# A change to a kernel

A Trainium2 kernel in Tile for eight cores. Each change is traced through the code before it is run; then its result is given, and at the end why.

## The inputs

From the reference program:

~~~python
D_MODEL = 1024
BATCH = 1
SEQ = 1024
DEPTH = 1
EPS = 1e-6
POOL_WINDOWS = (2, 4, 8, 16)
N_POOL_GROUPS = len(POOL_WINDOWS)
POOL_WIDTH = D_MODEL // 2
POOL_GC = POOL_WIDTH // N_POOL_GROUPS
HEAD_DIM = 64
N_Q_HEADS = (D_MODEL // 2) // HEAD_DIM
N_KV_HEADS = 2
GROUP = N_Q_HEADS // N_KV_HEADS
ATTN_WIDTH = N_Q_HEADS * HEAD_DIM
KV_WIDTH = N_KV_HEADS * HEAD_DIM
WINDOW = 128
BLOCK = 128
NEG_INF = -1e30
ROPE_THETA = 500000.0
ROT_DIM = HEAD_DIM // 4
N_BRANCHES = 2
GATE_WIDTH = N_BRANCHES * D_MODEL
IN_SPLITS = (POOL_WIDTH, POOL_WIDTH + ATTN_WIDTH, POOL_WIDTH + ATTN_WIDTH + KV_WIDTH,
             POOL_WIDTH + ATTN_WIDTH + 2 * KV_WIDTH)
IN_WIDTH = POOL_WIDTH + ATTN_WIDTH + 2 * KV_WIDTH + GATE_WIDTH
D_FF = 4 * D_MODEL
kernel_name = "hybrid_pool_swa_sink_gated_block"
_drawn_inputs = setup_float32
def setup_float32(seed: int = 0) -> dict:
    key = jax.random.key(0)
    ks = jax.random.split(key, 16)
    nrm = jax.random.normal
    f32 = jnp.float32
    def gain(k):
        return 1.0 + 0.1 * nrm(k, (DEPTH, D_MODEL), f32)
    return {
        "x": nrm(ks[0], (BATCH, SEQ, D_MODEL), f32),
        "g_mix_pre": gain(ks[1]),
        "w_in": nrm(ks[2], (DEPTH, D_MODEL, IN_WIDTH), f32) * D_MODEL ** -0.5,
        "b_in": 0.02 * nrm(ks[3], (DEPTH, IN_WIDTH), f32),
        "w_pool": nrm(ks[4], (DEPTH, N_POOL_GROUPS, POOL_GC, POOL_GC), f32) * POOL_GC ** -0.5,
        "pool_scale": 1.0 + 0.1 * nrm(ks[5], (DEPTH, POOL_WIDTH), f32),
        "attn_sinks": 0.5 * nrm(ks[6], (DEPTH, N_Q_HEADS), f32),
        "w_branch_pool": nrm(ks[7], (DEPTH, POOL_WIDTH, D_MODEL), f32) * POOL_WIDTH ** -0.5,
        "w_branch_attn": nrm(ks[8], (DEPTH, ATTN_WIDTH, D_MODEL), f32) * ATTN_WIDTH ** -0.5,
        "w_out": nrm(ks[9], (DEPTH, D_MODEL, D_MODEL), f32) * D_MODEL ** -0.5,
        "g_mix_post": gain(ks[10]),
        "g_mlp_pre": gain(ks[11]),
        "w_up": nrm(ks[12], (DEPTH, D_MODEL, D_FF), f32) * D_MODEL ** -0.5,
        "w_down": nrm(ks[13], (DEPTH, D_FF, D_MODEL), f32) * D_FF ** -0.5,
        "g_mlp_post": gain(ks[14]),
    }
def setup_float32(seed=0):
    import zlib
    import numpy as np
    out = dict(_drawn_inputs(seed))
    spreads = {}
    factors = {'b_in': 3.3, 'attn_sinks': 8.0}
    for name, (base, spread) in spreads.items():
        noise = np.random.default_rng([zlib.crc32(name.encode()), seed]).standard_normal(out[name].shape)
        drawn = base * np.exp(spread * noise) if base else spread * noise
        out[name] = __import__('jax').numpy.asarray(drawn.astype(out[name].dtype))
    for name, factor in factors.items():
        out[name] = (out[name] * factor).astype(out[name].dtype)
    return out
def setup_inputs():
    return {k: jnp.asarray(v).astype(jnp.bfloat16) for k, v in setup_float32(0).items()}
~~~

## The kernel

This version passes the check below. Lines that stand in the diff are not repeated here, as marked.

~~~python
import numpy as np
import ml_dtypes
from concourse import mybir
import concourse.bass as bass
from concourse.libnrt import logical_to_physical_core_id, get_dma_mask_from_physical, PhysicalAddress
BF = mybir.dt.bfloat16
# ... lines 7 to 13 stand in the diff
def input_shard_spec():
    return {
        "x": (None, ("core_a", "core_b", "hbm"), None),
        "w_up": (None, None, "hbm"),
        "w_down": (None, "hbm", None),
    }
def _tables():
    pos = np.arange(1024, dtype=np.float32)
    inv = np.float32(500000.0) ** (-np.arange(0, 16, 2, dtype=np.float32) / np.float32(16))
    ang = pos[:, None] * inv[None, :].astype(np.float32)
    c, s = np.cos(ang), np.sin(ang)
    rope = np.concatenate([c, c, -s, s], axis=1).astype(np.float32)
# ... lines 26 to 38 stand in the diff
            so = core * 128 + src
            own = ((so[:, None] <= t[None, :]) & (so[:, None] > t[None, :] - w)) / cnt[None, :]
# ... lines 41 to 48 stand in the diff
    ph = logical_to_physical_core_id(lg, arm.node_id_4 & 1, trn_type="TRN2")
    pa = PhysicalAddress.from_phys(ph)
    return pa, get_dma_mask_from_physical(arm.pa.phys, ph)
def _first8(mask):
    bits = [e for e in range(16) if mask >> e & 1][-8:]
    return sum(1 << e for e in bits)
def kernel(tc, ins, outs):
# ... lines 56 to 65 stand in the diff
        tc.tile_pool(name="ps", bufs=8, space=bass.MemoryType.PSUM) as psp,
    ):
        def bank(dt=F32):
            n = 512 if dt == F32 else 1024
# ... lines 70 to 189 stand in the diff
            S16 = rope[:, 16:32].unsqueeze(1)
            def rotary(dst, src, nh, nm):
                ta = T(f"ra{nm}", [128, nh, 16], F32)
                tb_ = T(f"rb{nm}", [128, nh, 16], F32)
                nc.vector.tensor_tensor(ta[:], src[:, :, 0:16], C16.to_broadcast([128, nh, 16]), op=ALU.mult)
                nc.vector.tensor_tensor(tb_[:, :, 0:8], src[:, :, 8:16], S16[:, :, 0:8].to_broadcast([128, nh, 8]), op=ALU.mult)
                nc.vector.tensor_tensor(tb_[:, :, 8:16], src[:, :, 0:8], S16[:, :, 8:16].to_broadcast([128, nh, 8]), op=ALU.mult)
                for d_ in dst:
                    nc.vector.tensor_tensor(d_, ta[:], tb_[:], op=ALU.add)
            kvb = proj(wkv, 256, 1024)
            kd = T("kd", [128, 2, 2, 64])
            ksrc = kvb[:, 0:128].rearrange("p (h d) -> p h d", h=2)
            for dup in range(2):
# ... lines 203 to 245 stand in the diff
            den = T("den", [128, 8], F32)
            esk = T("esk", [128, 8], F32)
# ... lines 248 to 278 stand in the diff
                    for c in range(2):
                        h = h2 * 2 + i
# ... lines 281 to 286 stand in the diff
                vs = 256 + (h // 4) * 64
                o = ob[lo:lo + 64, (h // 2) * 128:(h // 2) * 128 + 128]
                nc.tensor.matmul(o, lhsT=prevh[:, vs:vs + 64], rhs=pT[:, h, 0, :], start=True, stop=False)
# ... lines 290 to 379 stand in the diff
~~~

## The check

Each version is built for the chip and then run in the instruction-level simulator with its race detector on. The run must end, and the outputs must be finite and agree with the reference within bounds. A version can fail by a data race, a semaphore race, a deadlock, NaN or inf, wrong values, a read of memory that it has not written, or a refusal by the build. The simulator fills memory that was never written with NaN and refuses most reads of bytes that still belong to an earlier tile. Tile gives a tile its slot at its first write; tiles of one tag take their slots in the order in which the code first writes them, while other ready work may be reordered; a deadlock over slots is found when the kernel is built.

## Change 1, to the kernel above

~~~diff
--- before.py
+++ after.py
@@ -7,7 +7,6 @@
 F32 = mybir.dt.float32
 ALU = mybir.AluOpType
 ACTF = mybir.ActivationFunctionType
-PE = mybir.EngineType.PE
 D = 1024
 EPS = 1e-6
 NEG = -1e30
@@ -26,13 +25,12 @@
     q = np.arange(128)[:, None]
     k = np.arange(128)[None, :]
     m_own = np.where(k <= q, 0.0, NEG)
-    tab = np.zeros((8, 128, 1408), dtype=np.float32)
+    tab = np.zeros((8, 128, 1280), dtype=np.float32)
     src = np.arange(128)
     for core in range(8):
         m_prev = np.where((k > q) & (core > 0), 0.0, NEG)
         tab[core, :, 0:128] = m_prev
         tab[core, :, 128:256] = m_own
-        tab[core, :, 256:384] = np.eye(128)
         for g, w in enumerate((2, 4, 8, 16)):
             t = core * 128 + np.arange(128)
             cnt = np.minimum(t + 1, w).astype(np.float32)
@@ -41,8 +39,8 @@
             own = own - np.eye(128)
             sp = so - 128
             prev = ((sp[:, None] > t[None, :] - w) & (sp[:, None] >= 0)) / cnt[None, :]
-            tab[core, :, 384 + g * 128:512 + g * 128] = own
-            tab[core, :, 896 + g * 128:1024 + g * 128] = prev
+            tab[core, :, 256 + g * 128:384 + g * 128] = own
+            tab[core, :, 768 + g * 128:896 + g * 128] = prev
     return rope, tab.astype(ml_dtypes.bfloat16)
 def _peer(arm, rank):
     lg = arm.logical - arm.logical % 8 + rank
@@ -56,10 +54,11 @@
     nc = tc.nc
     out = outs[0]
     G = [list(range(8))]
+    POOL, SP, PE = mybir.EngineType.Pool, mybir.EngineType.SP, mybir.EngineType.PE
     rope_np, tab_np = _tables()
     rope_d = nc.inline_tensor(rope_np, name="rope_tab")
     tab_d = nc.inline_tensor(tab_np, name="core_tab")
-    pid = nc.sync.partition_id()
+    id_d = nc.inline_tensor(np.eye(128).astype(ml_dtypes.bfloat16), name="ident_tab")
     with (
         tc.tile_pool(name="w", bufs=1) as wp,
         tc.tile_pool(name="a", bufs=1) as ap,
@@ -70,120 +69,144 @@
             return psp.tile([128, n], dt, name="bank", tag="bank")
         def T(name, shape, dt=BF):
             return ap.tile(shape, dt, name=name)
+        issued = []
+        def load(dst, src, depth=3):
+            d = nc.sync.dma_start(out=dst, in_=src)
+            if len(issued) >= depth:
+                tc.add_manual_dep(d.ins, issued[-depth].ins.name, mybir.DependencyInfo(mybir.DependencyClass.Sync, mybir.DependencyReason.DATA), reason="pace")
+            issued.append(d)
         xs = T("xs", [128, D])
-        nc.sync.dma_start(out=xs[:], in_=ins["x"][0, :, :])
+        ident = T("ident", [128, 128])
+        load(xs[:], ins["x"][0, :, :])
+        load(ident[:], id_d[:, :])
+        nhalf = T("nhalf", [128, 1], F32)
+        nc.vector.memset(nhalf[:], -0.5)
+        warm = T("warm", [128, 1], F32)
+        nc.scalar.activation(warm[:], nhalf[:], ACTF.Exp)
         win = ins["w_in"][0].rearrange("(k p) c -> p k c", p=128)
         wkv = wp.tile([128, 8, 256], BF, name="wkv")
-        nc.sync.dma_start(out=wkv[:], in_=win[:, :, 1024:1280])
-        tab = T("tab", [128, 1408])
-        rope = T("rope", [128, 32], F32)
-        nc.sync.dma_start(out=tab[:], in_=tab_d[:][bass.ds(pid, 1), :, :].rearrange("a p c -> p (a c)"))
-        nc.sync.dma_start(out=rope[:], in_=rope_d[:][bass.ds(pid * 128, 128), :])
+        load(wkv[:], win[:, :, 1024:1280])
         vecs = T("vecs", [128, 128])
         brow = T("brow", [128, 1280])
-        nc.gpsimd.memset(brow[:], 0.0)
-        nc.gpsimd.memset(vecs[:], 0.0)
-        nc.scalar.dma_start(out=vecs[0:8, :], in_=ins["g_mix_pre"][0].rearrange("(k p) -> k p", p=128))
-        nc.scalar.dma_start(out=vecs[8:24, :], in_=ins["b_in"][0, 1280:3328].rearrange("(k p) -> k p", p=128))
-        nc.scalar.dma_start(out=vecs[24:32, :], in_=ins["g_mlp_pre"][0].rearrange("(k p) -> k p", p=128))
-        nc.scalar.dma_start(out=vecs[32:36, :], in_=ins["pool_scale"][0].rearrange("(k p) -> k p", p=128))
-        nc.scalar.dma_start(out=brow[0:1, :], in_=ins["b_in"][0:1, 0:1280])
+        e0 = T("e0", [128, 128])
+        nc.vector.memset(vecs[:], 0.0)
+        nc.vector.memset(brow[:], 0.0)
+        nc.vector.memset(e0[:], 0.0)
+        nc.vector.memset(e0[0:1, :], 1.0)
+        nc.gpsimd.dma_start(out=vecs[0:8, :], in_=ins["g_mix_pre"][0].rearrange("(k p) -> k p", p=128))
+        nc.gpsimd.dma_start(out=vecs[16:20, :], in_=ins["pool_scale"][0].rearrange("(k p) -> k p", p=128))
+        nc.gpsimd.dma_start(out=brow[0:1, :], in_=ins["b_in"][0:1, 0:1280])
         sink = T("sink", [128, 8])
-        nc.scalar.dma_start(out=sink[:], in_=ins["attn_sinks"][0:1, :].partition_broadcast(128) if False else ins["attn_sinks"][0].partition_broadcast(128))
+        nc.gpsimd.dma_start(out=sink[:], in_=ins["attn_sinks"][0].partition_broadcast(128))
+        pid = nc.sync.partition_id()
+        hb = pid % 2
+        rope = T("rope", [128, 32], F32)
+        load(rope[:], rope_d[:][bass.ds(pid * 128, 128), :])
+        bgrow = T("bgrow", [8, 128])
+        load(bgrow[:], ins["b_in"][0].rearrange("(k p) -> k p", p=128)[bass.ds(hb * 8 + 10, 8), :])
         wu = wp.tile([128, 8, 512], BF, name="wu", tag="wu")
-        nc.sync.dma_start(out=wu[:], in_=win[:, :, 0:512])
+        for i in range(2):
+            load(wu[:, 4 * i:4 * i + 4, :], win[:, 4 * i:4 * i + 4, 0:512])
         wq = wp.tile([128, 8, 512], BF, name="wq", tag="wq")
-        nc.sync.dma_start(out=wq[:], in_=win[:, :, 512:1024])
+        for i in range(2):
+            load(wq[:, 4 * i:4 * i + 4, :], win[:, 4 * i:4 * i + 4, 512:1024])
+        tab = T("tab", [128, 1280])
+        wg = wp.tile([128, 8, 1024], BF, name="wg")
+        for i in range(4):
+            load(wg[:, :, 256 * i:256 * i + 256], win[:, :, bass.ds(hb * 1024 + 1280 + 256 * i, 256)])
+            if i == 0:
+                load(tab[:], tab_d[:][bass.ds(pid, 1), :, :].rearrange("a p c -> p (a c)"))
         wpool = wp.tile([128, 4, 128], BF, name="wpool")
-        nc.sync.dma_start(out=wpool[:], in_=ins["w_pool"][0].rearrange("g c d -> c g d"))
-        wg = []
+        load(wpool[:], ins["w_pool"][0].rearrange("g c d -> c g d"))
+        wbp = wp.tile([128, 4, 1024], BF, name="wbp")
+        wba = wp.tile([128, 4, 1024], BF, name="wba")
+        for t, nm in ((wbp, "w_branch_pool"), (wba, "w_branch_attn")):
+            for i in range(2):
+                load(t[:, :, 512 * i:512 * i + 512], ins[nm][0].rearrange("(k p) c -> p k c", p=128)[:, :, 512 * i:512 * i + 512])
+        gpost = T("gpost", [128, D])
+        load(gpost[:], ins["g_mix_post"][0].partition_broadcast(128))
+        gmlp = T("gmlp", [128, D])
+        load(gmlp[:], ins["g_mlp_pre"][0].partition_broadcast(128))
+        wo = wp.tile([128, 8, 1024], BF, name="wo")
         for i in range(4):
-            t = wp.tile([128, 8, 512], BF, name=f"wg{i}", tag=f"big{i}")
-            nc.sync.dma_start(out=t[:], in_=win[:, :, 1280 + 512 * i:1792 + 512 * i])
-            wg.append(t)
-        wbp = wp.tile([128, 4, 1024], BF, name="wbp")
-        nc.sync.dma_start(out=wbp[:], in_=ins["w_branch_pool"][0].rearrange("(k p) c -> p k c", p=128))
-        wba = wp.tile([128, 4, 1024], BF, name="wba")
-        nc.sync.dma_start(out=wba[:], in_=ins["w_branch_attn"][0].rearrange("(k p) c -> p k c", p=128))
-        wo = wp.tile([128, 8, 1024], BF, name="wo")
-        for i in range(2):
-            nc.sync.dma_start(out=wo[:, 4 * i:4 * i + 4, :], in_=ins["w_out"][0].rearrange("(k p) c -> p k c", p=128)[:, 4 * i:4 * i + 4, :])
-        gpost = T("gpost", [128, D])
-        nc.sync.dma_start(out=gpost[:], in_=ins["g_mix_post"][0].partition_broadcast(128))
+            load(wo[:, 2 * i:2 * i + 2, :], ins["w_out"][0].rearrange("(k p) c -> p k c", p=128)[:, 2 * i:2 * i + 2, :])
         wup = []
-        for i in range(4):
-            t = wp.tile([128, 8, 512], BF, name=f"wup{i}")
-            nc.sync.dma_start(out=t[:], in_=ins["w_up"][0].rearrange("(k p) c -> p k c", p=128)[:, :, 512 * i:512 * i + 512])
+        for i in range(8):
+            t = wp.tile([128, 8, 256], BF, name=f"wup{i}")
+            load(t[:], ins["w_up"][0].rearrange("(k p) c -> p k c", p=128)[:, :, 256 * i:256 * i + 256])
             wup.append(t)
         gfin = T("gfin", [128, D])
-        nc.sync.dma_start(out=gfin[:], in_=ins["g_mlp_post"][0].partition_broadcast(128))
+        load(gfin[:], ins["g_mlp_post"][0].partition_broadcast(128))
         wdn = []
-        for i in range(4):
-            t = wp.tile([128, 4, 1024], BF, name=f"wdn{i}", tag=f"big{i}")
-            nc.sync.dma_start(out=t[:], in_=ins["w_down"][0].rearrange("(k p) c -> p k c", p=128)[:, 4 * i:4 * i + 4, :])
+        for i in range(8):
+            t = wp.tile([128, 2, 1024], BF, name=f"wdn{i}")
+            load(t[:], ins["w_down"][0].rearrange("(k p) c -> p k c", p=128)[:, 2 * i:2 * i + 2, :])
             wdn.append(t)
         mask = tab[:, 0:256]
-        ident = tab[:, 256:384]
-        band_o = tab[:, 384:896].rearrange("p (g r) -> p g r", g=4)
-        band_p = tab[:, 896:1408].rearrange("p (g r) -> p g r", g=4)
-        e0 = T("e0", [128, 128])
-        nc.gpsimd.memset(e0[:], 0.0)
-        nc.gpsimd.memset(e0[0:1, :], 1.0)
+        band_o = tab[:, 256:768].rearrange("p (g r) -> p g r", g=4)
+        band_p = tab[:, 768:1280].rearrange("p (g r) -> p g r", g=4)
         own = T("own", [128, 896])
         prevh = T("prevh", [128, 896])
+        hT = T("hT", [128, 2, 8, 128])
+        tho = T("tho", [128, 2, 8, 128])
+        th = T("th", [128, 2, 8, 128])
         x2T = T("x2T", [128, 2, 8, 128])
         fpart = T("fpart", [128, D])
         frecv = T("frecv", [128, D])
         fin = T("fin", [128, D])
         every = T("every", [128, 8, D])
-        with tc.collective(
-            replica_groups=G,
-            shared_outs=[prevh[:], x2T[:, 1], frecv[:], every[:]],
-            sems=4,
-        ) as cc:
-            def p2p(dst, src, sem, step, half=False):
-                for arm in tc.SwitchCoreId([mybir.EngineType.Pool], n=256):
-                    r = arm.logical % 8
-                    peer = (r ^ 1) if step == "pair" else (r + 1) % 8
-                    pa, m = _peer(arm, peer)
-                    if step != "pair":
-                        m = _first8(m)
-                    cc.remote_dma(dst, src, remote_sem=cc.sems[sem], pid=pa.pnc, routing_id=pa.rid, dma_engine_mask=m)
-                cc.wait_inc(cc.sems[sem], 16 if step == "pair" else 8, acquire=[dst])
-            nhalf = T("nhalf", [128, 1], F32)
-            nc.vector.memset(nhalf[:], -0.5)
+        with (
+            tc.collective(
+                replica_groups=G,
+                shared_outs=[prevh[:], hT[:, 1], th[:], x2T[:, 1], frecv[:], every[:]],
+                sems=8,
+            ) as cc,
+            tc.manual_schedule(engines={PE}),
+        ):
+            def send(arm, rank, dst, src, sem, mask_of=lambda m: m):
+                pa, m = _peer(arm, rank)
+                cc.remote_dma(dst, src, remote_sem=cc.sems[sem], pid=pa.pnc, routing_id=pa.rid, dma_engine_mask=mask_of(m))
+            def pair_exchange(dst, src, sem):
+                for arm in tc.SwitchCoreId([POOL], n=256):
+                    send(arm, (arm.logical % 8) ^ 1, dst, src, sem)
+                cc.wait_inc(cc.sems[sem], 16, acquire=[dst])
+            nsink = T("nsink", [128, 8], F32)
             vb = bank(BF)
-            nc.tensor.transpose(vb[:, 0:128], vecs[:], ident)
-            vt = T("vt", [128, 36], F32)
-            nc.vector.tensor_copy(vt[:], vb[:, 0:36])
-            bgh = T("bgh", [128, 16], F32)
-            nc.vector.tensor_scalar(bgh[:], vb[:, 8:24], 0.5, None, op0=ALU.mult)
-            nsink = T("nsink", [128, 8], F32)
+            nc.tensor.transpose(vb[:, 0:128], vecs[:], ident[:])
+            nc.tensor.transpose(vb[:, 128:136], bgrow[:], ident[0:8, 0:8])
+            vt = T("vt", [128, 20], F32)
+            bgh = T("bgh", [128, 8], F32)
+            gT = vt[:, 0:8]
+            pscT = vt[:, 16:20]
+            junk = T("junk", [128, D])
+            ss0 = T("ss0", [128, 2], F32)
+            r0 = T("r0", [128, 1], F32)
+            nc.scalar.activation(junk[:, 0:512], xs[:, 0:512], ACTF.Square, scale=1.0 / 32, accum_out=ss0[:, 0:1])
+            nc.vector.scalar_tensor_tensor(junk[:, 512:1024], xs[:, 512:1024], 1.0 / D, xs[:, 512:1024], op0=ALU.mult, op1=ALU.mult, accum_out=ss0[:, 1:2])
+            nc.vector.scalar_tensor_tensor(r0[:], ss0[:, 0:1], EPS, ss0[:, 1:2], op0=ALU.add, op1=ALU.add)
+            nc.gpsimd.tensor_tensor(r0[:], r0[:], nhalf[:], op=ALU.pow)
+            nc.vector.tensor_copy(vt[:], vb[:, 0:20])
+            nc.vector.tensor_scalar(bgh[:], vb[:, 128:136], 0.5, None, op0=ALU.mult)
             nc.vector.tensor_scalar(nsink[:], sink[:], -1.0, None, op0=ALU.mult)
-            gT = vt[:, 0:8]
-            gmlpT = vt[:, 24:32]
-            pscT = vt[:, 32:36]
-            junk = T("junk", [128, D])
-            ss0 = T("ss0", [128, 1], F32)
-            r0 = T("r0", [128, 1], F32)
-            nc.scalar.activation(junk[:], xs[:], ACTF.Square, accum_out=ss0[:])
-            nc.vector.tensor_scalar(r0[:], ss0[:], 1.0 / D, EPS, op0=ALU.mult, op1=ALU.add)
-            nc.gpsimd.tensor_tensor(r0[:], r0[:], nhalf[:], op=ALU.pow)
             xh = T("xh", [128, D])
-            nc.vector.tensor_scalar(xh[:], xs[:], r0[:], None, op0=ALU.mult)
-            hT = T("hT", [128, 8, 128])
             for hf in range(2):
+                nc.vector.tensor_scalar(xh[:, hf * 512:hf * 512 + 512], xs[:, hf * 512:hf * 512 + 512], r0[:], None, op0=ALU.mult)
                 tb = bank(BF)
                 for k in range(4):
                     kk = hf * 4 + k
-                    nc.tensor.transpose(tb[:, k * 128:(k + 1) * 128], xh[:, kk * 128:(kk + 1) * 128], ident)
-                nc.vector.tensor_tensor(
-                    hT[:, hf * 4:hf * 4 + 4, :], tb[:, 0:512].rearrange("p (k r) -> p k r", k=4),
-                    gT[:, hf * 4:hf * 4 + 4].unsqueeze(2).to_broadcast([128, 4, 128]), op=ALU.mult)
+                    nc.tensor.transpose(tb[:, k * 128:(k + 1) * 128], xh[:, kk * 128:(kk + 1) * 128], ident[:])
+                if hf == 0:
+                    nc.vector.tensor_tensor(
+                        hT[:, 0, 0:4, :], tb[:, 0:512].rearrange("p (k r) -> p k r", k=4),
+                        gT[:, 0:4].unsqueeze(2).to_broadcast([128, 4, 128]), op=ALU.mult)
+                else:
+                    for k in range(4):
+                        nc.scalar.activation(hT[:, 0, 4 + k, :], tb[:, k * 128:(k + 1) * 128], ACTF.Copy, scale=gT[:, 4 + k:5 + k])
+            pair_exchange(hT[:, 1], hT[:, 0], 0)
             def proj(w, ncol, boff):
                 b = bank()
                 for k in range(8):
-                    nc.tensor.matmul(b[:, 0:ncol], lhsT=hT[:, k, :], rhs=w[:, k, :], start=(k == 0), stop=False)
+                    nc.tensor.matmul(b[:, 0:ncol], lhsT=hT[:, 0, k, :], rhs=w[:, k, :], start=(k == 0), stop=False)
                 nc.tensor.matmul(b[:, 0:ncol], lhsT=e0[:], rhs=brow[:, boff:boff + ncol], start=False, stop=True)
                 return b
             C16 = rope[:, 0:16].unsqueeze(1)
@@ -203,43 +226,36 @@
                 nc.scalar.copy(kd[:, :, dup, 16:64], ksrc[:, :, 16:64])
             rotary([kd[:, :, 0, 0:16], kd[:, :, 1, 0:16]], ksrc, 2, "k")
             nc.scalar.copy(own[:, 256:384], kvb[:, 128:256])
+            ub = proj(wu, 512, 0)
+            nc.scalar.copy(own[:, 384:896], ub[:])
             ktb = bank(BF)
             for kv in range(2):
-                nc.tensor.transpose(ktb[:, kv * 128:(kv + 1) * 128], kd[:, kv].rearrange("p a d -> p (a d)"), ident)
+                nc.tensor.transpose(ktb[:, kv * 128:(kv + 1) * 128], kd[:, kv].rearrange("p a d -> p (a d)"), ident[:])
             nc.vector.tensor_copy(own[:, 0:256], ktb[:, 0:256])
-            ub = proj(wu, 512, 0)
-            nc.scalar.copy(own[:, 384:896], ub[:])
-            p2p(prevh[:], own[:], 0, "next")
+            for arm in tc.SwitchCoreId([POOL], n=256):
+                send(arm, (arm.logical + 1) % 8, prevh[:], own[:], 1, _first8)
+            cc.wait_inc(cc.sems[1], 8, acquire=[prevh[:]])
             qb = proj(wq, 512, 512)
             qn = T("qn", [128, 8, 64])
             qsrc = qb[:].rearrange("p (h d) -> p h d", h=8)
             nc.scalar.copy(qn[:, :, 16:64], qsrc[:, :, 16:64])
             rotary([qn[:, :, 0:16]], qsrc, 8, "q")
+            def gates(who, g):
+                b = bank()
+                for e in range(4):
+                    ee = g * 4 + e
+                    for k in range(8):
+                        nc.tensor.matmul(b[:, e * 128:(e + 1) * 128], lhsT=wg[:, k, ee * 128:(ee + 1) * 128], rhs=hT[:, who, k, :], start=(k == 0), stop=(k == 7))
+                for e in range(4):
+                    ee = g * 4 + e
+                    nc.scalar.activation(tho[:, who, ee, :], b[:, e * 128:(e + 1) * 128], ACTF.Tanh, bias=bgh[:, ee:ee + 1], scale=0.5)
+            gates(0, 0)
             qT = T("qT", [128, 4, 128])
             qtb = bank(BF)
             for c in range(4):
-                nc.tensor.transpose(qtb[:, c * 128:(c + 1) * 128], qn[:, 2 * c:2 * c + 2, :].rearrange("p h d -> p (h d)"), ident)
+                nc.tensor.transpose(qtb[:, c * 128:(c + 1) * 128], qn[:, 2 * c:2 * c + 2, :].rearrange("p h d -> p (h d)"), ident[:])
             nc.vector.tensor_copy(qT[:], qtb[:, 0:512].rearrange("p (c r) -> p c r", c=4))
-            th = T("th", [128, 16, 128])
-            for gq in range(4):
-                b = bank()
-                for e in range(4):
-                    for k in range(8):
-                        nc.tensor.matmul(b[:, e * 128:(e + 1) * 128], lhsT=wg[gq][:, k, e * 128:(e + 1) * 128], rhs=hT[:, k, :], start=(k == 0), stop=(k == 7))
-                for e in range(4):
-                    i = gq * 4 + e
-                    nc.scalar.activation(th[:, i, :], b[:, e * 128:(e + 1) * 128], ACTF.Tanh, bias=bgh[:, i:i + 1], scale=0.5)
-            db = bank()
-            for g in range(4):
-                nc.tensor.matmul(db[:, g * 128:(g + 1) * 128], lhsT=own[:, 384 + g * 128:512 + g * 128], rhs=band_o[:, g, :], start=True, stop=False)
-                nc.tensor.matmul(db[:, g * 128:(g + 1) * 128], lhsT=prevh[:, 384 + g * 128:512 + g * 128], rhs=band_p[:, g, :], start=False, stop=True)
-            dT = T("dT", [128, 4, 128])
-            nc.vector.tensor_copy(dT[:], db[:].rearrange("p (g r) -> p g r", g=4))
-            mb = bank()
-            for g in range(4):
-                nc.tensor.matmul(mb[:, g * 128:(g + 1) * 128], lhsT=wpool[:, g, :], rhs=dT[:, g, :], start=True, stop=True)
-            ypT = T("ypT", [128, 4, 128])
-            nc.vector.tensor_tensor(ypT[:], mb[:].rearrange("p (g r) -> p g r", g=4), pscT.unsqueeze(2).to_broadcast([128, 4, 128]), op=ALU.mult)
+            gates(0, 1)
             P = T("P", [128, 8, 256])
             mx = T("mx", [128, 8], F32)
             negm = T("negm", [128, 8], F32)
@@ -248,31 +264,54 @@
             rec = T("rec", [128, 8], F32)
             diag = T("diag", [128, 8, 128])
             pT = T("pT", [128, 8, 2, 128])
-            for j in range(2):
-                for pr in range(2):
+            svs = []
+            for pr in range(2):
+                for j in range(2):
                     sb = bank()
                     sv = sb[:].rearrange("p (h k) -> p h k", h=2)
-                    nc.tensor.matmul(sv, lhsT=ident, rhs=mask.unsqueeze(1).to_broadcast([128, 2, 256]), start=True, stop=False)
-                    lo = j * 64
-                    for i in range(2):
-                        h = 4 * pr + 2 * i + j
-                        nc.tensor.matmul(sv[:, i, 0:128], lhsT=qT[lo:lo + 64, h // 2, :], rhs=prevh[lo:lo + 64, pr * 128:pr * 128 + 128], start=False, stop=False)
-                        nc.tensor.matmul(sv[:, i, 128:256], lhsT=qT[lo:lo + 64, h // 2, :], rhs=own[lo:lo + 64, pr * 128:pr * 128 + 128], start=False, stop=(i == 1))
-                    h0 = 4 * pr + j
-                    hs = slice(h0, h0 + 3, 2)
-                    nc.vector.tensor_reduce(mx[:, hs], sv, mybir.AxisListType.X, ALU.max)
-                    nc.vector.scalar_tensor_tensor(negm[:, hs], mx[:, hs], -0.125, nsink[:, hs], op0=ALU.mult, op1=ALU.min)
-                    for i in range(2):
-                        h = h0 + 2 * i
-                        nc.scalar.activation(P[:, h, :], sv[:, i, :], ACTF.Exp, bias=negm[:, h:h + 1], scale=0.125, accum_out=den[:, h:h + 1])
-            nc.vector.tensor_tensor(esk[:], negm[:], nsink[:], op=ALU.subtract)
-            nc.scalar.activation(esk[:], esk[:], ACTF.Exp)
-            nc.vector.tensor_tensor(den[:], den[:], esk[:], op=ALU.add)
-            nc.vector.reciprocal(rec[:], den[:])
-            for hf in range(2):
+                    nc.tensor.matmul(sv, lhsT=ident[:], rhs=mask.unsqueeze(1).to_broadcast([128, 2, 256]), start=True, stop=False)
+                    svs.append((pr, j, sv))
+            for pr, j, sv in svs:
+                lo = j * 64
+                for i in range(2):
+                    h = 4 * pr + 2 * i + j
+                    nc.tensor.matmul(sv[:, i, 128:256], lhsT=qT[lo:lo + 64, h // 2, :], rhs=own[lo:lo + 64, pr * 128:pr * 128 + 128], start=False, stop=False)
+                    nc.tensor.matmul(sv[:, i, 0:128], lhsT=qT[lo:lo + 64, h // 2, :], rhs=prevh[lo:lo + 64, pr * 128:pr * 128 + 128], start=False, stop=(i == 1))
+            for pr, j, sv in svs:
+                h0 = 4 * pr + j
+                hs = slice(h0, h0 + 3, 2)
+                nc.vector.tensor_reduce(mx[:, hs], sv, mybir.AxisListType.X, ALU.max)
+                nc.vector.scalar_tensor_tensor(negm[:, hs], mx[:, hs], -0.125, nsink[:, hs], op0=ALU.mult, op1=ALU.min)
+                for i in range(2):
+                    h = h0 + 2 * i
+                    nc.scalar.activation(P[:, h, :], sv[:, i, :], ACTF.Exp, bias=negm[:, h:h + 1], scale=0.125, accum_out=den[:, h:h + 1])
+            for g in range(2):
+                hs = slice(4 * g, 4 * g + 4)
+                nc.vector.tensor_tensor(esk[:, hs], negm[:, hs], nsink[:, hs], op=ALU.subtract)
+                nc.scalar.activation(esk[:, hs], esk[:, hs], ACTF.Exp)
+                nc.vector.tensor_tensor(den[:, hs], den[:, hs], esk[:, hs], op=ALU.add)
+                nc.vector.reciprocal(rec[:, hs], den[:, hs])
                 nc.vector.tensor_tensor(
-                    diag[:, hf * 4:hf * 4 + 4, :], ident.unsqueeze(1).to_broadcast([128, 4, 128]),
-                    rec[:, hf * 4:hf * 4 + 4].unsqueeze(2).to_broadcast([128, 4, 128]), op=ALU.mult)
+                    diag[:, hs, :], ident[:].unsqueeze(1).to_broadcast([128, 4, 128]),
+                    rec[:, hs].unsqueeze(2).to_broadcast([128, 4, 128]), op=ALU.mult)
+            db = bank()
+            for g in range(4):
+                nc.tensor.matmul(db[:, g * 128:(g + 1) * 128], lhsT=own[:, 384 + g * 128:512 + g * 128], rhs=band_o[:, g, :], start=True, stop=False)
+                nc.tensor.matmul(db[:, g * 128:(g + 1) * 128], lhsT=prevh[:, 384 + g * 128:512 + g * 128], rhs=band_p[:, g, :], start=False, stop=True)
+            dT = T("dT", [128, 4, 128])
+            nc.vector.tensor_copy(dT[:], db[:].rearrange("p (g r) -> p g r", g=4))
+            gates(1, 0)
+            mb = bank()
+            for g in range(4):
+                nc.tensor.matmul(mb[:, g * 128:(g + 1) * 128], lhsT=wpool[:, g, :], rhs=dT[:, g, :], start=True, stop=True)
+            ypT = T("ypT", [128, 4, 128])
+            nc.vector.tensor_tensor(ypT[:], mb[:].rearrange("p (g r) -> p g r", g=4), pscT.unsqueeze(2).to_broadcast([128, 4, 128]), op=ALU.mult)
+            gates(1, 1)
+            for arm in tc.SwitchCoreId([POOL], n=256):
+                r = arm.logical % 8
+                send(arm, r ^ 1, th[:, r % 2], tho[:, 1], 2)
+                send(arm, r, th[:, r % 2], tho[:, 0], 2)
+            cc.wait_inc(cc.sems[2], 32, acquire=[th[:]])
             for h2 in range(4):
                 tb = bank()
                 for i in range(2):
@@ -281,6 +320,19 @@
                         nc.tensor.matmul(tb[:, (i * 2 + c) * 128:(i * 2 + c + 1) * 128], lhsT=P[:, h, c * 128:(c + 1) * 128], rhs=diag[:, h, :], start=True, stop=True)
                 cp = nc.vector.tensor_copy if h2 % 2 == 0 else nc.scalar.copy
                 cp(pT[:, 2 * h2:2 * h2 + 2].rearrange("p h c r -> p (h c r)"), tb[:])
+            mT = T("mT", [128, 8, 128])
+            tp = T("tp", [128, 2, 512], F32)
+            ta = T("ta", [128, 2, 512], F32)
+            def branch(src, wgt, hf):
+                b = bank()
+                for e in range(4):
+                    ee = hf * 4 + e
+                    for k in range(4):
+                        nc.tensor.matmul(b[:, e * 128:(e + 1) * 128], lhsT=wgt[:, k, ee * 128:(ee + 1) * 128], rhs=src[:, k, :], start=(k == 0), stop=(k == 3))
+                return b
+            def gated(dst, b, s, hf):
+                nc.vector.scalar_tensor_tensor(dst[:, hf, :], th[:, s, hf * 4:hf * 4 + 4, :].rearrange("p e r -> p (e r)"), 1.0, b[:], op0=ALU.add, op1=ALU.mult)
+            pb = [branch(ypT, wbp, 0)]
             ob = bank()
             for h in range(8):
                 lo = (h % 2) * 64
@@ -290,90 +342,98 @@
                 nc.tensor.matmul(o, lhsT=own[:, vs:vs + 64], rhs=pT[:, h, 1, :], start=False, stop=True)
             yaT = T("yaT", [128, 4, 128])
             nc.scalar.copy(yaT[:], ob[:].rearrange("p (c r) -> p c r", c=4))
-            mT = T("mT", [128, 8, 128])
-            tp = T("tp", [128, 2, 512], F32)
-            ta = T("ta", [128, 2, 512], F32)
-            for src, wgt, dst, off in ((ypT, wbp, tp, 0), (yaT, wba, ta, 8)):
-                for hf in range(2):
-                    b = bank()
-                    for e in range(4):
-                        ee = hf * 4 + e
-                        for k in range(4):
-                            nc.tensor.matmul(b[:, e * 128:(e + 1) * 128], lhsT=wgt[:, k, ee * 128:(ee + 1) * 128], rhs=src[:, k, :], start=(k == 0), stop=(k == 3))
-                    nc.vector.scalar_tensor_tensor(dst[:, hf, :], th[:, off + hf * 4:off + hf * 4 + 4, :].rearrange("p e r -> p (e r)"), 1.0, b[:], op0=ALU.add, op1=ALU.mult)
-                    if off:
-                        nc.vector.tensor_tensor(mT[:, hf * 4:hf * 4 + 4, :].rearrange("p e r -> p (e r)"), tp[:, hf, :], ta[:, hf, :], op=ALU.add)
-            mixb = [bank(), bank()]
-            ssm = T("ssm", [128, 2], F32)
+            pb.append(branch(ypT, wbp, 1))
             for hf in range(2):
+                gated(tp, pb[hf], 0, hf)
+            for hf in range(2):
+                b = branch(yaT, wba, hf)
+                gated(ta, b, 1, hf)
+                nc.vector.tensor_tensor(mT[:, hf * 4:hf * 4 + 4, :].rearrange("p e r -> p (e r)"), tp[:, hf, :], ta[:, hf, :], op=ALU.add)
+            gg = T("gg", [128, D])
+            xg = T("xg", [128, D], F32)
+            nc.gpsimd.tensor_tensor(gg[:], gpost[:], gmlp[:], op=ALU.mult)
+            nc.gpsimd.tensor_tensor(xg[:], xs[:], gmlp[:], op=ALU.mult)
+            COLS = ((0, 512), (512, 256), (768, 256))
+            ssm = T("ssm", [128, 4], F32)
+            mixs = []
+            mg = T("mg", [128, D], F32)
+            for ci, (c0, cn) in enumerate(COLS):
+                b = bank()
                 for k in range(8):
-                    nc.tensor.matmul(mixb[hf][:], lhsT=mT[:, k, :], rhs=wo[:, k, hf * 512:(hf + 1) * 512], start=(k == 0), stop=(k == 7))
-                nc.scalar.activation(junk[:, hf * 512:(hf + 1) * 512], mixb[hf][:], ACTF.Square, accum_out=ssm[:, hf:hf + 1])
+                    nc.tensor.matmul(b[:, 0:cn], lhsT=mT[:, k, :], rhs=wo[:, k, c0:c0 + cn], start=(k == 0), stop=(k == 7))
+                nc.scalar.activation(junk[:, c0:c0 + cn], b[:, 0:cn], ACTF.Square, scale=1.0 / 32, accum_out=ssm[:, ci:ci + 1])
+                nc.vector.tensor_tensor(mg[:, c0:c0 + cn], b[:, 0:cn], gg[:, c0:c0 + cn], op=ALU.mult)
+                mixs.append(b)
             r1 = T("r1", [128, 1], F32)
-            nc.vector.tensor_tensor(r1[:], ssm[:, 0:1], ssm[:, 1:2], op=ALU.add)
-            nc.vector.tensor_scalar(r1[:], r1[:], 1.0 / D, 4 * EPS, op0=ALU.mult, op1=ALU.add)
+            nc.vector.scalar_tensor_tensor(ssm[:, 3:4], ssm[:, 0:1], 4 * EPS, ssm[:, 1:2], op0=ALU.add, op1=ALU.add)
+            nc.vector.tensor_tensor(r1[:], ssm[:, 3:4], ssm[:, 2:3], op=ALU.add)
             nc.gpsimd.tensor_tensor(r1[:], r1[:], nhalf[:], op=ALU.pow)
             xff = wp.tile([128, 2, D], F32, name="xff", tag="wq")
             x2 = xff[:, 0, :]
             x2b = T("x2b", [128, D])
-            for hf in range(2):
-                sl = slice(hf * 512, (hf + 1) * 512)
-                nc.vector.scalar_tensor_tensor(x2[:, sl], mixb[hf][:], r1[:], gpost[:, sl], op0=ALU.mult, op1=ALU.mult)
-                nc.vector.tensor_tensor(x2[:, sl], x2[:, sl], xs[:, sl], op=ALU.add)
-                nc.scalar.copy(x2b[:, sl], x2[:, sl])
+            for q4 in range(4):
+                sl = slice(q4 * 256, q4 * 256 + 256)
+                nc.vector.scalar_tensor_tensor(x2b[:, sl], mg[:, sl], r1[:], xg[:, sl], op0=ALU.mult, op1=ALU.add)
                 tb = bank(BF)
-                for k in range(4):
-                    kk = hf * 4 + k
-                    nc.tensor.transpose(tb[:, k * 128:(k + 1) * 128], x2b[:, kk * 128:(kk + 1) * 128], ident)
-                nc.vector.tensor_tensor(
-                    x2T[:, 0, hf * 4:hf * 4 + 4, :], tb[:, 0:512].rearrange("p (k r) -> p k r", k=4),
-                    gmlpT[:, hf * 4:hf * 4 + 4].unsqueeze(2).to_broadcast([128, 4, 128]), op=ALU.mult)
-            p2p(x2T[:, 1], x2T[:, 0], 1, "pair")
-            ss2 = T("ss2", [128, 1], F32)
+                for k in range(2):
+                    kk = q4 * 2 + k
+                    nc.tensor.transpose(tb[:, k * 128:(k + 1) * 128], x2b[:, kk * 128:(kk + 1) * 128], ident[:])
+                nc.scalar.copy(x2T[:, 0, 2 * q4:2 * q4 + 2, :].rearrange("p k r -> p (k r)"), tb[:, 0:256])
+            pair_exchange(x2T[:, 1], x2T[:, 0], 3)
+            for ci, (c0, cn) in enumerate(COLS):
+                sl = slice(c0, c0 + cn)
+                nc.vector.scalar_tensor_tensor(x2[:, sl], mixs[ci][:, 0:cn], r1[:], gpost[:, sl], op0=ALU.mult, op1=ALU.mult)
+            nc.vector.tensor_tensor(x2, x2, xs[:], op=ALU.add)
             msq = T("msq", [128, 1], F32)
-            nc.scalar.activation(junk[:], x2, ACTF.Square, accum_out=ss2[:])
-            nc.vector.tensor_scalar(msq[:], ss2[:], 1.0 / D, EPS, op0=ALU.mult, op1=ALU.add)
-            s2 = T("s2", [128, 1], F32)
-            nc.vector.reciprocal(s2[:], msq[:])
-            s4 = T("s4", [128, 1], F32)
-            nc.vector.tensor_tensor(s4[:], s2[:], s2[:], op=ALU.mult)
+            e4 = T("e4", [128, 1], F32)
+            nc.scalar.activation(junk[:], x2, ACTF.Square, scale=1.0 / 32, accum_out=msq[:])
+            nc.vector.tensor_scalar(msq[:], msq[:], EPS, None, op0=ALU.add)
+            nc.vector.tensor_tensor(e4[:], msq[:], msq[:], op=ALU.mult)
+            nc.vector.tensor_scalar(e4[:], e4[:], EPS, None, op0=ALU.mult)
             ffT = wp.tile([128, 2, 16, 128], BF, name="ffT", tag="wu")
             def up(who, g):
                 b = bank()
                 for e in range(4):
+                    w = wup[g * 2 + e // 2]
                     for k in range(8):
-                        nc.tensor.matmul(b[:, e * 128:(e + 1) * 128], lhsT=wup[g][:, k, e * 128:(e + 1) * 128], rhs=x2T[:, who, k, :], start=(k == 0), stop=(k == 7))
+                        nc.tensor.matmul(b[:, e * 128:(e + 1) * 128], lhsT=w[:, k, (e % 2) * 128:(e % 2) * 128 + 128], rhs=x2T[:, who, k, :], start=(k == 0), stop=(k == 7))
                 rl = ap.tile([128, 512], BF, name="rl", tag="rl", bufs=3)
                 nc.scalar.activation(rl[:], b[:], ACTF.Relu)
                 nc.vector.tensor_tensor(ffT[:, who, 4 * g:4 * g + 4, :].rearrange("p e r -> p (e r)"), rl[:], rl[:], op=ALU.mult)
-            for who, g in ((0, 0), (0, 1), (1, 0), (0, 2), (1, 1), (0, 3), (1, 2), (1, 3)):
+            for who, g in ((0, 0), (0, 1), (0, 2), (1, 0), (0, 3), (1, 1), (1, 2), (1, 3)):
                 up(who, g)
-            def down(who, hf):
-                b = bank()
+            def down(b, who, c0, cn, last=True):
                 for f in range(16):
-                    nc.tensor.matmul(b[:], lhsT=ffT[:, who, f, :], rhs=wdn[f // 4][:, f % 4, hf * 512:(hf + 1) * 512], start=(f == 0), stop=(f == 15))
-                return b
+                    nc.tensor.matmul(b[:, 0:cn], lhsT=ffT[:, who, f, :], rhs=wdn[f // 2][:, f % 2, c0:c0 + cn], start=(f == 0), stop=(last and f == 15))
             for hf in range(2):
-                b = down(1, hf)
+                b = bank()
+                down(b, 1, hf * 512, 512)
                 nc.scalar.copy(fpart[:, hf * 512:(hf + 1) * 512], b[:])
-            p2p(frecv[:], fpart[:], 2, "pair")
-            ff = xff[:, 1, :]
-            ssf = T("ssf", [128, 2], F32)
+            pair_exchange(frecv[:], fpart[:], 4)
+            fg = xff[:, 1, :]
+            ssf = T("ssf", [128, 4], F32)
+            for ci, (c0, cn) in enumerate(COLS):
+                b = bank()
+                down(b, 0, c0, cn, last=False)
+                nc.tensor.matmul(b[:, 0:cn], lhsT=ident[:], rhs=frecv[:, c0:c0 + cn], start=False, stop=True)
+                nc.scalar.activation(junk[:, c0:c0 + cn], b[:, 0:cn], ACTF.Square, scale=1.0 / 32, accum_out=ssf[:, ci:ci + 1])
+                nc.vector.tensor_tensor(fg[:, c0:c0 + cn], b[:, 0:cn], gfin[:, c0:c0 + cn], op=ALU.mult)
+            rf = T("rf", [128, 1], F32)
+            nc.vector.scalar_tensor_tensor(ssf[:, 3:4], ssf[:, 0:1], e4[:], ssf[:, 1:2], op0=ALU.add, op1=ALU.add)
+            nc.vector.tensor_tensor(rf[:], ssf[:, 3:4], ssf[:, 2:3], op=ALU.add)
+            nc.gpsimd.tensor_tensor(rf[:], rf[:], nhalf[:], op=ALU.pow)
             for hf in range(2):
                 sl = slice(hf * 512, (hf + 1) * 512)
-                b = down(0, hf)
-                nc.vector.tensor_tensor(ff[:, sl], b[:], frecv[:, sl], op=ALU.add)
-                nc.scalar.activation(junk[:, sl], ff[:, sl], ACTF.Square, accum_out=ssf[:, hf:hf + 1])
-            rf = T("rf", [128, 1], F32)
-            nc.vector.tensor_tensor(rf[:], ssf[:, 0:1], ssf[:, 1:2], op=ALU.add)
-            nc.vector.tensor_scalar(rf[:], rf[:], 1.0 / D, s4[:], op0=ALU.mult, op1=ALU.mult)
-            nc.vector.tensor_scalar(rf[:], rf[:], EPS, None, op0=ALU.add)
-            nc.gpsimd.tensor_tensor(rf[:], rf[:], nhalf[:], op=ALU.pow)
-            nc.vector.tensor_tensor(rf[:], rf[:], s2[:], op=ALU.mult)
-            for hf in range(2):
-                sl = slice(hf * 512, (hf + 1) * 512)
-                nc.vector.scalar_tensor_tensor(ff[:, sl], ff[:, sl], rf[:], gfin[:, sl], op0=ALU.mult, op1=ALU.mult)
-                nc.vector.tensor_tensor(fin[:, sl], ff[:, sl], x2[:, sl], op=ALU.add)
-            cc.remote_dma_broadcast_einops(every[:], fin[:], remote_sem=cc.sems[3], repeat="R p f -> S p R f")
-            cc.wait_inc(cc.sems[3], 16, acquire=[every[:]])
-            nc.sync.dma_start(out=out[0].rearrange("(r p) f -> p r f", p=128), in_=every[:])
+                nc.vector.scalar_tensor_tensor(fin[:, sl], fg[:, sl], rf[:], x2[:, sl], op0=ALU.mult, op1=ALU.add)
+            orow = out[0].rearrange("(r p) f -> r p f", p=128)
+            for arm in tc.SwitchCoreId([POOL, SP], n=256):
+                r = arm.logical % 8
+                if r:
+                    send(arm, arm.logical * 0, every[:, r, :], fin[:], 5, _first8)
+                else:
+                    for hf in range(2):
+                        sl = slice(hf * 512, (hf + 1) * 512)
+                        nc.sync.dma_start(out=orow[0, :, sl], in_=fin[:, sl])
+                    cc.wait_inc(cc.sems[5], 56, acquire=[every[:]])
+                    for rr in range(1, 8):
+                        nc.sync.dma_start(out=orow[rr], in_=every[:, rr, :])
~~~

### Trace

1. The diff, in order.
 - `PE` moves into `kernel`, beside `POOL` and `SP`.
 - `tab` shrinks to 1280 columns; the identity becomes `id_d`.
 - Loads go through `load`, with a dependency on the third load before.
 - Vector memsets `vecs`, `brow`, `e0`; Pool queue loads the small rows; `bgrow` is new.
 - `wg` becomes one half-width tile; `gmlp` is new; `wup` and `wdn` become eight tiles each, and `wdn` loses its shared tag `big{i}`.
 - `hT` doubles, `tho` is new, sems go from 4 to 8, and PE gets a manual schedule.
 - Semaphores: 0 (hT pair), 1 (prevh), 2 (th), 3 (x2T), 4 (frecv), 5 (every).
 - Gates are split between the two cores of a pair; attention and branch order moves.
 - `gg`, `xg`, `mg` are new; the mixer output has three column pieces.
 - The final norm uses `e4`; only rank 0 writes `out`.

2. Tables. `own` goes to 256 + 128g and `prev` to 768 + 128g; for g = 0, 1, 3 the ends are 384, 512, 768 and 896, 1024, 1280. The views `tab[:, 256:768]` and `tab[:, 768:1280]` match, and the mask stays at 0:256.

3. Vectors. `vecs[0:8]` and `vecs[16:20]` are loaded after a full memset, so the transpose reads no unwritten byte. `vt` holds columns 0:20, giving `gT` 0:8 and `pscT` 16:20. `bgrow` takes rows hb * 8 + 10 of `b_in` in rows of 128: element 1280 for hb = 0, 2304 for hb = 1. That matches `wg` columns 1280 and 2304. The transpose of [8, 128] with `ident[0:8, 0:8]` gives [128, 8] at `vb[:, 128:136]`. These agree.

4. Gates. Does each core get both halves? Core r keeps half r % 2. It sends `tho[:, 1]`, computed from the peer's `hT`, to the peer's `th[:, r % 2]`, and `tho[:, 0]` to its own `th[:, r % 2]`. Core 0 thus gets `th[:, 0]` from itself and `th[:, 1]` from core 1. `gated` uses 0 for pool and 1 for attention, the order of the old 16 gate tiles. The wait of 32 is the whole sum of two sends of 16, so a partial arrival of both cannot meet it, provided each mask has 16 bits; the mask of a core to itself lies in a library not printed.

5. PSUM banks, with PE in code order and eight slots. The sequence is vb, tb, tb, kvb, ub, ktb, qb, gates, qtb, gates, four sv, db, gates, mb, gates, four tb, pb, ob, pb. Can a slot wait on a later PE instruction? The four sv banks are released by the maxima and Exp, which need only earlier matmuls. `pb[0]` and `pb[1]` are released by `gated`, which needs sem 2, fed by gates issued earlier on PE. In the mixer three banks stay held by `mixs` until `r1`, which needs only those matmuls; five remain for the four transposes. No cycle shows.

6. Accumulation in sv. The mask matmul has `start=True` over the whole 512 columns, and the later ones have `start=False` on the same bank, each adding once. The PSUM page says such a matmul adds where the bit is set. Four sv tiles sit in four banks, so no start clears another. In `gates`, each of four column groups closes before the next start clears the bits; no later add goes to a closed group.

7. Norms. Square with scale 1/32 sums to the mean of 1024. `r1` is (mean + 4 EPS)^-0.5, fitting a mix that is twice the true one. `x2b` is mg * r1 + xs * gmlp, equal to x2 * gmlp. For the final norm, unnormalised squared ff needs EPS * msq^2, which is `e4`. The formula holds. `frecv` enters through an identity matmul.

8. Ending. Ranks 1 to 7 send with `_first8`, so 7 * 8 = 56. `every[:, 0]` is never written, but the loop reads only 1 to 7. Whether outputs of other cores are compared stands in no printed line.

9. Space. The diff removes a shared tag and adds tiles, so the total is formed in bytes per partition. Pool `w`, one slot per tag:
 - wkv 4096, wu 8192, wq 8192, wg 16384, wpool 1024, wbp 8192, wba 8192, wo 16384: 70656.
 - wup 8 * (8 * 256 * 2) = 32768; wdn 8 * (2 * 1024 * 2) = 32768.
 - Total 136192. `ffT` and `xff` are 8192 each and fit in the tags wu and wq.

10. Pool `a`, with `bufs=1` and each name its own slot:
 - Loaded tiles: xs 2048, ident 256, vecs 256, brow 2560, e0 256, rope 128, bgrow 256, tab 2560, gpost, gmlp, gfin 6144: 14464.
 - own, prevh 3584; hT, tho, th, x2T 16384; fpart, frecv, fin 6144; every 16384: 42496.
 - junk, xh 4096; rotary tiles 1280; kd 512; qn, qT 2048: 7936.
 - P 4096, diag 2048, pT 4096, dT, ypT, yaT 3072, mT 2048, tp, ta 8192: 23552.
 - gg 2048, xg 4096, mg 4096, x2b 2048, rl 3 * 1024 = 3072: 15360.
 - Total 103808 before the [128, 1] to [128, 20] tiles.

11. Sum: 136192 + 103808 = 240000 bytes. The Trainium skill's SBUF page gives 224 KiB = 229376 bytes per partition on trn2, of which about 208 KiB = 212992 remain after the descriptor scratch. The total exceeds the usable amount by about 27000 bytes and the physical amount by 10624.

12. Is the sum's method sound against the passing version? There `w` is 4096 + 16384 + 1024 + 32768 (big, shared) + 16384 + 16384 + 32768 = 119808. `a` comes to about 85100: the list above without ident, bgrow, gmlp, tho, gg, xg, mg and half of hT, with tab at 2816. That is about 204900, under 212992, so it fits. The growth is 16384 from the lost `big` sharing, 8192 from xg and mg, 4096 from tho, 6144 from gmlp, gg and the larger hT, and 256 net from the tables: 35072. Both pools stay open to the end of the kernel, and without `offset=` slots are shared only inside a tag, so dead tiles such as `wkv` or `xh` give nothing back.

13. Weighing. Arithmetic, gates, banks and semaphore counts close as far as printed. The self-send mask and the single writer of `out` stay open, but both come after the build. The space excess is met at allocation, on every schedule. The forecast is a refusal by the build for lack of SBUF; the remaining doubt is whether the allocator can overlay tiles of different tags.

Verdict before the run: the build refuses it (chance of passing: 21 in 100).

### Result

The version was refused by the build.

~~~text
ValueError: Not enough space for pool "a" with 102.03125 kb per partition, max_allocated=0 in MemoryType.SB. There was 74.84375 kb per partition left
Pool allocated at kernel.py:76
~~~

## Trying a fix

Steps 9 to 12 found this fault. Pool "a" needs 102.03125 kb where 74.84375 kb is left, so 27.1875 kb is missing. Separate `wdn{i}` slots cost 32 kb; a repair must let them reuse weights dead before `down`: `wg`, `wbp` and `wba`, exactly 32 kb.

~~~diff
--- before.py
+++ after.py
@@ -112,5 +112,5 @@
             load(wq[:, 4 * i:4 * i + 4, :], win[:, 4 * i:4 * i + 4, 512:1024])
         tab = T("tab", [128, 1280])
-        wg = wp.tile([128, 8, 1024], BF, name="wg")
+        wg = wp.tile([128, 8, 1024], BF, name="wg", tag="wg")
         for i in range(4):
             load(wg[:, :, 256 * i:256 * i + 256], win[:, :, bass.ds(hb * 1024 + 1280 + 256 * i, 256)])
@@ -119,6 +119,6 @@
         wpool = wp.tile([128, 4, 128], BF, name="wpool")
         load(wpool[:], ins["w_pool"][0].rearrange("g c d -> c g d"))
-        wbp = wp.tile([128, 4, 1024], BF, name="wbp")
-        wba = wp.tile([128, 4, 1024], BF, name="wba")
+        wbp = wp.tile([128, 4, 1024], BF, name="wbp", tag="wbp")
+        wba = wp.tile([128, 4, 1024], BF, name="wba", tag="wba")
         for t, nm in ((wbp, "w_branch_pool"), (wba, "w_branch_attn")):
             for i in range(2):
@@ -139,8 +139,10 @@
         load(gfin[:], ins["g_mlp_post"][0].partition_broadcast(128))
         wdn = []
-        for i in range(8):
-            t = wp.tile([128, 2, 1024], BF, name=f"wdn{i}")
-            load(t[:], ins["w_down"][0].rearrange("(k p) c -> p k c", p=128)[:, 2 * i:2 * i + 2, :])
-            wdn.append(t)
+        for tg, nk in (("wg", 8), ("wbp", 4), ("wba", 4)):
+            t = wp.tile([128, nk, 1024], BF, name=f"wdn_{tg}", tag=tg)
+            for j in range(nk // 2):
+                i = len(wdn)
+                load(t[:, 2 * j:2 * j + 2, :], ins["w_down"][0].rearrange("(k p) c -> p k c", p=128)[:, 2 * i:2 * i + 2, :])
+                wdn.append(t[:, 2 * j:2 * j + 2, :])
         mask = tab[:, 0:256]
         band_o = tab[:, 256:768].rearrange("p (g r) -> p g r", g=4)
~~~

The space left for pool "a" rises by 32 kb to 106.84375 kb, 4.8125 kb above its need. The last loads now wait for `gates(1, 1)` and the branch matmuls, all ahead of `down` on PE, and no earlier load depends on them, so no slot cycle shows. Open risks are faults hidden until now: the mask of the self-send, the sole writer of `out`, and races in the new exchanges. Chance of passing: 68 in 100.

The patched version passed the check.

The run confirms that 32 kb from the shared tags makes both pools fit, and that the risks named in the forecast do not fail the check; the patched version was not run on a chip. The patch cures the fault. It gives up separate `wdn{i}` slots: their loads wait until `wg`, `wbp` and `wba` are released. The "must" of the try is too strict: any change that gives back the missing 27.1875 kb would fit. Moving dead or late `a` tiles into weight slots is another place, but `P`, `pT`, `xg` and `mg` hold only 16 kb together, so those four alone would not be enough.

## Why change 1 failed

The rule is the build's: the pools that are open together must fit the partition, which the SBUF page puts at about 208 KiB usable on trn2, and without `offset=` only tiles of one tag share a slot. Before the change, the four `wdn{i}` tiles took the `big{i}` slots of the gate weights, so the down weights needed no space of their own. Of the growth of 35072 bytes, 16384 come from pool `w` and 18688 from the new and wider tiles of pool `a`; the old version left less than 8000 bytes free, so either part alone would have been refused.

On a chip. The build refuses this version, so no program exists and nothing reaches a chip.

The trace in hindsight. The forecast was right, and steps 9 to 11 decided it. Recounted, `a` is 104480 with the small tiles, which step 10 explicitly left out, and the space is 212832, so step 11's "about 27000" was 27840 in full. Step 12's 119808, about 204900 and 35072 also recount. The result settles step 13's doubt: without `offset=`, the allocator does not overlay tiles of different tags. The refusal left open the self-send mask of step 4 and the single writer of step 8. The patched version changes neither and passes, so the check accepts both.

To carry over. When a change drops a shared pool tag, or adds or widens tiles, and no tile is placed with `offset=`, add up every tag's bytes per partition, its largest tile times its `bufs`, over all the open SBUF pools and compare the sum with about 208 KiB, since tiles that are dead but differently tagged then give nothing back.
